# A change to a kernel

A Trainium2 kernel in raw Bass. Each change is traced through the code before it is run; then its result is given, and at the end why.

## The inputs

From the reference program:

~~~python
D_MODEL = 1024
BATCH = 1
SEQ = 1024
DEPTH = 2
DEC_BATCH = 8
DEC_SEQ = 8
PAST_LEN = 256
PAGE_SIZE = 128
N_A = DEPTH // 2
N_B = DEPTH - N_A
RET_HEADS = 8
RET_DK = D_MODEL // RET_HEADS
RET_DV = 2 * RET_DK
RET_QK_W = RET_HEADS * RET_DK
RET_V_W = RET_HEADS * RET_DV
RET_IN_W = 2 * RET_QK_W + 2 * RET_V_W
RET_CHUNK = 128
ROPE_BASE = 10000.0
SB_HEADS = 16
SB_DH = D_MODEL // SB_HEADS
SB_W = SB_HEADS * SB_DH
SB_IN_W = 2 * SB_W
SB_QBLOCK = 128
SB_BIAS_INIT = -6.0
EPS = 1e-6
kernel_name = "yoco_retention_stickbreaking_step"
F32 = jnp.float32
_drawn_inputs = setup_inputs
def setup_inputs(seed: int = 0) -> dict:
    key = jax.random.key(seed)
    ks = jax.random.split(key, 24)
    n_pages = PAST_LEN // PAGE_SIZE
    n_used = DEC_BATCH * n_pages
    n_pool = n_used + max(n_used // 4, 1)
    nrm = jax.random.normal
    page_table = jax.random.permutation(ks[0], n_pool)[:n_used].reshape(DEC_BATCH, n_pages).astype(jnp.int32)
    return {
        "x_prompt": nrm(ks[1], (BATCH, SEQ, D_MODEL), F32),
        "x_sample": nrm(ks[2], (DEC_BATCH, DEC_SEQ, D_MODEL), F32),
        "state_ret": 0.1 * nrm(ks[3], (N_A, DEC_BATCH, RET_HEADS, RET_DK, RET_DV), F32),
        "cache_k": nrm(ks[4], (n_pool, PAGE_SIZE, SB_HEADS, SB_DH), F32),
        "cache_v": nrm(ks[5], (n_pool, PAGE_SIZE, SB_HEADS, SB_DH), F32),
        "page_table": page_table,
        "c_prompt": nrm(ks[6], (BATCH, D_MODEL), F32),
        "c_sample": nrm(ks[7], (DEC_BATCH, D_MODEL), F32),
        "ada_w": nrm(ks[8], (DEPTH, D_MODEL, 3 * D_MODEL), F32) * D_MODEL ** -0.5,
        "ada_b": 0.01 * nrm(ks[9], (DEPTH, 3 * D_MODEL), F32),
        "norm_g": 1.0 + 0.05 * nrm(ks[10], (DEPTH, D_MODEL), F32),
        "ret_w_in": nrm(ks[11], (N_A, D_MODEL, RET_IN_W), F32) * D_MODEL ** -0.5,
        "ret_norm_g": 1.0 + 0.05 * nrm(ks[12], (N_A, RET_V_W), F32),
        "ret_w_out": nrm(ks[13], (N_A, RET_V_W, D_MODEL), F32) * RET_V_W ** -0.5,
        "kv_norm_g": 1.0 + 0.05 * nrm(ks[14], (D_MODEL,), F32),
        "w_kv": nrm(ks[15], (D_MODEL, 2 * SB_W), F32) * D_MODEL ** -0.5,
        "sb_q_g": 1.0 + 0.05 * nrm(ks[16], (N_B, SB_DH), F32),
        "sb_k_g": 1.0 + 0.05 * nrm(ks[17], (SB_DH,), F32),
        "sb_w_in": nrm(ks[18], (N_B, D_MODEL, SB_IN_W), F32) * D_MODEL ** -0.5,
        "sb_w_out": nrm(ks[19], (N_B, SB_W, D_MODEL), F32) * SB_W ** -0.5,
        "sb_bias": SB_BIAS_INIT + 0.5 * nrm(ks[20], (N_B, SB_HEADS), F32),
    }
def setup_inputs(seed=0):
    import zlib
    import numpy as np
    out = dict(_drawn_inputs(seed))
    spreads = {}
    factors = {'ret_norm_g': 2.675, 'sb_q_g': 42.999, 'sb_bias': 5.026}
    for name, (base, spread) in spreads.items():
        noise = np.random.default_rng([zlib.crc32(name.encode()), seed]).standard_normal(out[name].shape)
        drawn = base * np.exp(spread * noise) if base else spread * noise
        out[name] = __import__('jax').numpy.asarray(drawn.astype(out[name].dtype))
    for name, factor in factors.items():
        out[name] = (out[name] * factor).astype(out[name].dtype)
    return out
~~~

## The kernel

This version passes the check below. Parts that the changes do not touch are left out, as marked.

~~~python
import math
from contextlib import ExitStack
import concourse.bass as bass
from concourse import mybir
from concourse.alu_op_type import AluOpType as ALU
ACT = mybir.ActivationFunctionType
AX = mybir.AxisListType
F32 = mybir.dt.float32
F32R = mybir.dt.float32r
I32 = mybir.dt.int32
P = 128
D = 1024
KD = D // P
SEQ = 1024
NPT = SEQ // P
NT = NPT + 1
DB, DS = 8, 8
# ... lines 18 to 23 left out
DK, DV = 128, 256
AH = 16
DH = 64
NB = 512
EPS = 1e-6
FAR = -2.0 ** 30
def semaphores(nc, ctx, *prefixes):
    made = []
    def named(prefix):
        def sem(name):
            made.append(nc.alloc_semaphore(f"{prefix}_{name}"))
            return made[-1]
# ... lines 36 to 58 left out
def build_program(nc, t_in, t_out):
    ctx = ExitStack()
    with ctx:
        persist = Persistent(nc, ctx, t_in)
        banks = ExitStack()
        at = nc.sbuf_base
        with ExitStack() as joined:
            hw_sem, rt_sem, ro_sem, kq_sem = semaphores(nc, joined, "hw", "rt", "ro", "kq")
            with ExitStack() as layer:
# ... lines 68 to 70 left out
                block = joined.enter_context(nc.Block(no_gpsimd_drain=True))
                first = FirstWeights(nc, "ro", t_in["ret_w_out"][0], H * DV // P)
                ahead = RetainedAhead(nc, at, banks.enter_context(nc.psum_tensor("rt_acc", [P, 2, NB], F32)), first)
                kept = retention_heads(nc, t_in, t_out, persist, h, head, first, ahead, block, rt_sem)
            late = ExitStack()
            late_sem = semaphores(nc, late, "pa")
            with ExitStack() as middle:
                pairs = PairBuffers(nc)
                rated = middle.enter_context(nc.sbuf_tensor("rated", [P, 3, NT], F32))
                x = middle.enter_context(nc.sbuf_tensor("x", [P, NT, D], F32))
                proj = Projection(nc)
                kq_stored = [late_sem(name) for name in ("kq_stored0", "kq_stored1", "kq_last_stored", "kq_parts")]
                with banks:
                    handed = retained_out(nc, t_in, persist, first, x, rated, proj, ahead, kept, block, ro_sem)
                shared_kv_and_queries(nc, t_in, t_out, persist, x, rated, proj, pairs, kq_stored, handed, block, kq_sem)
        first = FirstWeights(nc, "ao", t_in["sb_w_out"][0], KD)
        sa = SampleBuffers(nc, proj.kept)
        held = Held(nc, sa, pairs, ctx.enter_context(nc.psum_tensor("z", [P, 2, NB], F32)))
        attention(nc, t_in, t_out, persist, proj, first, sa, held, pairs, kq_stored, late, late_sem)
        output(nc, t_in, t_out, persist, first, sa, held)
class Persistent:
    def __init__(self, nc, ctx, t_in):
        def sb(name, shape, dt=F32):
            return ctx.enter_context(nc.sbuf_tensor(name, shape, dt))
# ... lines 95 to 98 left out
        self.gate = sb("gate", [NC, 2, D])
        self.parts = nc.alloc_sbuf_tensor_at("kq_parts", [P, 2, NB // P, P], F32R, offset=gate_at)
        self.cond_t = sb("cond_t", [P, KD, NC])
        self.norm_g = sb("norm_g", [P, KD])
        self.ret_g = sb("ret_g", [P, 2 * KD])
        self.k_gain = sb("k_gain", [P, DH])
        self.q_gain = sb("q_gain", [P, DH])
# ... lines 106 to 113 stand in the diff
        self.attended = nc.dram_tensor("attended", (D, NT * P), F32, kind="Internal").ap()
class Modulated:
    def __init__(self, nc, ctx):
        self.hi = ctx.enter_context(nc.sbuf_tensor("rt_h_hi", [P, KD, SEQ + 2 * NS], F32R))
        self.lo, self.raw = overlaid(nc, ctx, "rt_h_lo", "rt_h_raw", [P, KD, SEQ])
        self.raw_s = ctx.enter_context(nc.sbuf_tensor("rt_h_raw_s", [P, KD, NS], F32))
class HeadWeights:
    QKV = 2 * DK + DV
    def __init__(self, nc, loaded):
        QKV = self.QKV
        self.loaded = loaded
        self.at = at = at_top(nc, 2 * KD * (QKV + DV) * 4)
        self.g_hi = nc.alloc_sbuf_tensor_at("rt_g_hi", [P, KD, DV], F32R, offset=at)
        self.g_lo = nc.alloc_sbuf_tensor_at("rt_g_lo", [P, KD, DV], F32R, offset=at + KD * DV * 4)
        self.g_raw = nc.alloc_sbuf_tensor_at("rt_g_raw", [P, KD, DV], F32, offset=at + KD * DV * 4)
        at += 2 * KD * DV * 4
        self.w_hi = nc.alloc_sbuf_tensor_at("rt_w_hi", [P, KD, QKV], F32R, offset=at)
# ... lines 131 to 137 left out
def opening(nc, t_in, ps, h, head):
    ctx = ExitStack()
    with ctx:
        def sb(name, shape, dt=F32):
            return ctx.enter_context(nc.sbuf_tensor(f"op_{name}", shape, dt))
        sem = semaphores(nc, ctx, "op")
# ... lines 144 to 161 left out
        def bank(name, n=1):
            return ctx.enter_context(nc.psum_tensor(f"op_{name}", [P, n, NB], F32))
# ... lines 164 to 172 left out
        block = ctx.enter_context(nc.Block(no_gpsimd_drain=True))
        @block.sync
        def _(sp):
# ... lines 176 to 187 left out
        def _(pool):
# ... lines 189 to 198 left out
            for l in range(2):
                pool.dma_start(ps.gate[:, l, :], t_in["ada_b"][l:l + 1, 2 * D:3 * D].to_broadcast([NC, D])).then_inc(bias_loaded, 16)
            pool.dma_start(ps.k_gain[:], t_in["sb_k_g"].rearrange("(o n) -> o n", o=1).to_broadcast([P, DH])).then_inc(bias_loaded, 16)
            pool.dma_start(ps.q_gain[:], t_in["sb_q_g"].to_broadcast([P, DH])).then_inc(bias_loaded, 16)
# ... lines 203 to 207 left out
        def _(act):
# ... lines 209 to 221 left out
        def _(pe):
# ... lines 223 to 255 left out
        def _(dve):
# ... lines 257 to 303 left out
def tile_preparation(nc, ps, sem, sets, x, xn, full, squares, small, tr, proj, xn_free, h_free):
    ss, root, rstd = small[:, 0], small[:, 1], small[:, 2]
    squared, rooted, inverted, scaled = sem("x_squared"), sem("x_rooted"), sem("x_inverted"), sem("x_scaled")
    turned, sample_scaled, full_ready = sem("turned_x"), sem("sample_scaled"), sem("full_ready")
    h_hi_s, h_lo_s = sem("h_hi_s"), sem("h_lo_s")
    EARLY = proj.EARLY
# ... lines 310 to 314 left out
    def act_slot(act, n, s):
# ... lines 316 to 333 left out
        if here(n, t):
            q = order(n, t)
            act.wait_ge(full_ready, q + 1)
            h_free(act, n, t)
            nc.scalar.copy(proj.hi(t), full[:, q % 2, :, 0:rows(t)]).then_inc(h_hi_s, 1)
    def pe_slot(pe, n, s):
        t = s - 1
        if here(n, t):
            r, q = rows(t), order(n, t)
            pe.wait_ge(scaled, q + 1)
            if q >= 2:
                pe.wait_ge(full_ready, q - 1)
# ... lines 346 to 379 left out
def product(nc, dst, h_hi, h_lo, w_hi, w_lo, t, before=None):
# ... lines 381 to 395 left out
        self.stored, self.gates_loaded, self.first_lo = stored, gates_loaded, first_lo
# ... lines 397 to 415 left out
def retention_heads(nc, t_in, t_out, ps, h_in, w_of, first, ahead, block, sem):
    ctx = ExitStack()
    with ctx:
        def sb(name, shape, dt=F32):
            return ctx.enter_context(nc.sbuf_tensor(f"rt_{name}", shape, dt))
# ... lines 421 to 463 left out
        def bank(name, n=1):
            return ctx.enter_context(nc.psum_tensor(f"rt_{name}", [P, n, NB], F32))
        acc, acc_g = ahead.acc, bank("acc_g", 2)
        tr, sc, out, st = bank("tr"), bank("sc"), bank("out"), bank("st")
        consts = sem("consts")
# ... lines 469 to 474 left out
        rooted, inverted, rated, stored, cleared = sem("rooted"), sem("inverted"), sem("rated"), sem("stored"), sem("cleared")
        o_turned, o_out, last_stored = sem("o_turned"), sem("o_out"), sem("last_stored")
# ... lines 477 to 479 left out
        gates_stored, gates_loaded = sem("gates_stored"), sem("gates_loaded")
# ... lines 481 to 491 left out
        GATES = 5
        G_PARTS = [(0, 0), (0, 1), (1, 0), None, (1, 1), (2, 0), (2, 1), (3, 0), (3, 1)]
# ... lines 494 to 505 left out
        def _(sp):
# ... lines 507 to 543 left out
        def _(pool):
# ... lines 545 to 571 left out
        def _(pe):
# ... lines 573 to 629 left out
            def gates(i, ks):
# ... lines 631 to 668 left out
            def head(h, first=False):
# ... lines 670 to 691 left out
                for t in range(NT):
# ... lines 693 to 696 left out
                    else:
                        i, half = G_PARTS[t]
# ... lines 699 to 721 left out
        def _(act):
# ... lines 723 to 726 left out
            def take(h, t):
                r, kind = rows(t), 0 if t < NPT else 1
# ... lines 729 to 839 left out
        def _(dve):
# ... lines 841 to 866 left out
            def split_samples():
                dve.wait_ge(sample_hi, 1)
                nc.vector.tensor_tensor(h_hi[:, :, SEQ + NS:], h_raw_s[:], h_hi[:, :, SEQ:SEQ + NS].bitcast(F32), ALU.subtract).then_inc(h_lo_s, 1)
# ... lines 870 to 873 left out
            def gate_part(h):
                dve.wait_ge(gate_made, h + 2)
                for c in range(4):
                    gate = ps.gate[:, 0, c * DV:(c + 1) * DV]
# ... lines 878 to 911 left out
            def update(h, t):
# ... lines 913 to 922 left out
                else:
                    join(h)
                    dve.wait_ge(new_free, h + 1)
                    for n, src in enumerate((acc[:, 0], acc[:, 1], st[:, 0], tr[:, 0])):
                        pair = slice(2 * n, 2 * n + 2)
# ... lines 928 to 938 left out
            def split_w(h, q):
                dve.wait_ge(w_hi_s, h * 4 + (q + 1))
                part = slice(2 * q, 2 * q + 2)
                nc.vector.tensor_tensor(w_lo[:, part, :], w_raw[:, part, :], w_hi[:, part, :].bitcast(F32),
                                        ALU.subtract).then_inc(w_lo_s, 1)
            def split_g(h, q):
                dve.wait_ge(g_hi_s, h * 2 + (q + 1))
                part = slice(4 * q, 4 * q + 4)
                nc.vector.tensor_tensor(g_lo[:, part, :], g_raw[:, part, :], g_hi[:, part, :].bitcast(F32),
                                        ALU.subtract).then_inc(g_lo_s, 1)
# ... lines 949 to 977 left out
            def rest_ahead():
                dve.wait_ge(ahead_hi, 1)
                lo, hi, own = ahead.a_lo[:, 1], ahead.a_hi[:, 1], ahead.own
                nc.vector.tensor_tensor(lo[:, 0:own, :], ahead.a_raw[:, 1, 0:own, :], hi[:, 0:own, :].bitcast(F32), ALU.subtract)
                nc.vector.tensor_tensor(lo[:, own:, :], o_t[:, :, P:2 * P], hi[:, own:, :].bitcast(F32), ALU.subtract)
            def head(h, last, opens=False):
# ... lines 984 to 1026 left out
                if last:
                    take_turned(h, 4)
                    for k in range(first.KT):
                        dve.wait_ge(first_hi, k + 1)
                        dve.wait_ge(first_made, k + 1)
                        nc.vector.tensor_tensor(first.lo[:, k, :], first.raw[:, k, :], ahead.w_hi[:, k, :].bitcast(F32),
                                                ALU.subtract).then_inc(first_lo, 1)
# ... lines 1034 to 1039 left out
            dve.wait_ge(consts, 80)
# ... lines 1041 to 1053 left out
class SampleBuffers:
# ... lines 1055 to 1059 left out
    def __init__(self, nc, at):
# ... lines 1061 to 1076 left out
        self.k_t = sb("k_t", [P, 2, HP, NK])
# ... lines 1078 to 1080 left out
        self.o_own = sb("o_own", [P, 2, GR, DH])
# ... lines 1082 to 1087 left out
    def load_page(self, sp, t_in, cache, dst, entry, signal):
        page = sp.value_load(self.pages[0:1, bass.ds(entry, 1)], min_val=0, max_val=t_in[cache].shape[0] - 1)
        sp.dma_start(dst, t_in[cache][bass.ds(page, 1)].rearrange("o s h d -> (o s) (h d)")).then_inc(signal, 16)
class PairBuffers:
    def __init__(self, nc):
        self.at = at = -(-nc.sbuf_base // 32) * 32
        def sb(name, shape, dt=F32):
            nonlocal at
# ... lines 1096 to 1101 stand in the diff
        self.g_t = sb("g_t", [P, 2, SEQ])
        self.far_below = sb("far_below", [P, P])
        self.far_r = sb("far_r", [P, P], F32R)
# ... lines 1105 to 1109 left out
        self.queries_at = at
        self.q_lo = sb("q_lo0", [P, 2, SEQ], F32R)
        self.g_out = sb("g_out", [P, 2, NB])
# ... lines 1113 to 1125 stand in the diff
    def __init__(self, nc, sa, pairs, z):
        self.z = z
        self.at = pairs.at
        self.w_hi = nc.alloc_sbuf_tensor_at("ao_w_hi0", [P, KD, NB], F32R, offset=pairs.at)
        assert pairs.gates_at >= pairs.at + KD * NB * 4
        assert DB * sa.HP * sa.GW >= 2 * D
        self.gate_p = nc.alloc_sbuf_tensor_at("ao_gate_p", [P, D], F32, offset=sa.q_diag_at)
        self.gate_s = nc.alloc_sbuf_tensor_at("ao_gate_s", [NS, D], F32, offset=sa.q_diag_at + D * 4)
        self.scaled = nc.alloc_sbuf_tensor_at("ao_scaled", [P, 2, NB], F32, offset=pairs.gates_at)
        at = pairs.gates_at + SEQ * 4
        self.own_raw = nc.alloc_sbuf_tensor_at("ao_own_raw", [P, SEQ], F32, offset=at)
        self.own_lo = nc.alloc_sbuf_tensor_at("ao_own_lo", [P, SEQ], F32R, offset=at)
        self.a_hi = nc.alloc_sbuf_tensor_at("ao_a_hi", [P, NPT, KD, P], F32R, offset=pairs.queries_at)
        at = pairs.queries_at + KD * SEQ * 4
# ... lines 1140 to 1143 left out
        self.lo = nc.alloc_sbuf_tensor_at("ao_a_lo1", shape, F32R, offset=sa.freed)
    def hi(self, t):
        return self.a_hi[:, (t - self.FIRST - 1) % NPT]
def attention(nc, t_in, t_out, ps, proj, first, sa, held, pairs, kq_stored, ctx, sem):
    with ctx:
        def sb(name, shape, dt=F32):
            return ctx.enter_context(nc.sbuf_tensor(f"pa_{name}", shape, dt))
        PAIRS = AH // 2
        UNITS = PAIRS * NPT
        def where(u):
            pair, i = u // NPT, u % NPT
# ... lines 1155 to 1181 left out
        sb("pairs", [P, (pairs.end - pairs.at) // 4])
# ... lines 1183 to 1188 left out
        k_t = [pairs.k_t, sb("k_t1", [P, 2, SEQ], F32R)]
        q_hi = [pairs.q_hi, sb("q_hi1", [P, 2, SEQ], F32R)]
        q_lo = [pairs.q_lo, sb("q_lo1", [P, 2, SEQ], F32R)]
# ... lines 1192 to 1195 left out
        def bank(name, n=1):
            return ctx.enter_context(nc.psum_tensor(f"pa_{name}", [P, n, NB], F32))
# ... lines 1198 to 1201 left out
        stored = [sem("stored0"), sem("stored1")]
# ... lines 1203 to 1219 left out
        block = ctx.enter_context(nc.Block(no_gpsimd_drain=True))
# ... lines 1221 to 1258 left out
        def kq_landed(engine):
            for n, count in enumerate(KQ_STORES):
                engine.wait_ge(kq_stored[n], 16 * count)
        v_rows = t_out["v_prompt"][0].rearrange("(t p) h d -> p t (h d)", p=P)
        @block.sync
        def _(sp):
            def load_pair(pair):
                if pair >= 2:
                    sp.wait_ge(scored, ends[NPT * (pair - 1) - 1] + 1)
                load_heads(sp, ps, pair, k_t[pair % 2], q_hi[pair % 2], q_lo[pair % 2], heads_loaded[pair % 2])
            def load_v(pair):
                if pair >= 2:
                    sp.wait_ge(attended, sums_done(ends[NPT * (pair - 1) - 1]))
                src = v_rows[:, :, pair * 2 * DH:(pair + 1) * 2 * DH]
                sp.dma_start(v2[:, pair % 2], src).then_inc(loaded["v"][pair % 2], 16)
            def load_g(pair):
                if pair >= 2:
                    sp.wait_ge(stored[pair % 2], 16 * (pair // 2))
# ... lines 1277 to 1279 left out
                sp.dma_start(g_t[:, pair % 2, :], ps.g_cols[pair * P:(pair + 1) * P, 0:SEQ]).then_inc(loaded["g"][pair % 2], 16)
# ... lines 1281 to 1311 left out
            turned_at = {max(p for p in page_slots if page_slots[p][0] == b) + 1: b for b in range(DB)}
# ... lines 1313 to 1336 left out
            for n in range(2):
                sp.wait_ge(stored[n], 16 * len(range(n, PAIRS - 1, 2)))
# ... lines 1339 to 1344 left out
        def _(pool):
            def store_gates(t):
                pool.wait_ge(g_ready, t + 1)
                half = ps.g_cols[NB:2 * NB, :]
# ... lines 1349 to 1354 left out
            def store(pair):
                pool.wait_ge(gated, pair + 1)
# ... lines 1357 to 1369 left out
        def _(pe):
# ... lines 1371 to 1393 left out
            def score(p):
# ... lines 1395 to 1408 left out
                pair, t = where(at.u)
# ... lines 1410 to 1433 left out
            def attend(p):
# ... lines 1435 to 1443 left out
                pair, t = where(at.u)
# ... lines 1445 to 1536 left out
            for k in range(KD):
                pe.wait_ge(wo_lo_s, k + 1)
                lo = held.lo[:, 1, k, :] if k < held.LOADED else held.own_lo[:, t * P:(t + 1) * P]
# ... lines 1540 to 1543 left out
        def _(act):
# ... lines 1545 to 1631 left out
        def _(dve):
# ... lines 1633 to 1703 left out
            def gate(u):
                pair, t = where(u)
# ... lines 1706 to 1755 left out
            def rest_a(t):
                dve.wait_ge(a_hi_s, t - held.FIRST)
                cols, hi = slice(t * P, (t + 1) * P), held.hi(t)
# ... lines 1759 to 1773 left out
def retained_out(nc, t_in, ps, first, x, rated, proj, ahead, kept, block, sem):
    ctx = ExitStack()
    with ctx:
        def sb(name, shape, dt=F32):
            return ctx.enter_context(nc.sbuf_tensor(f"ro_{name}", shape, dt))
# ... lines 1779 to 1804 left out
        normed, turned, full_ready, h_hi_s, h_lo_s = sem("normed"), sem("turned"), sem("full_ready"), sem("h_hi_s"), sem("h_lo_s")
# ... lines 1806 to 1808 left out
        EARLY = proj.EARLY
# ... lines 1810 to 1818 left out
        def _(sp):
# ... lines 1820 to 1829 left out
            sp.wait_ge(kept.stored, (H - 1) * 64 + 32)
# ... lines 1831 to 1845 left out
        def _(pe):
            def turn(t):
                pe.wait_ge(normed, t + 1)
                if t:
                    pe.wait_ge(full_ready, t)
# ... lines 1851 to 1853 left out
            for s, (n, t) in enumerate(steps):
# ... lines 1855 to 1859 left out
                for k in range(KT):
# ... lines 1861 to 1866 left out
                    hi, lo = w_hi[:, slot(n, k), :], w_lo[n][:, k, :]
# ... lines 1868 to 1877 left out
        def _(act):
# ... lines 1879 to 1892 left out
            def split_h(t):
                act.wait_ge(full_ready, t + 1)
                nc.scalar.copy(proj.hi(t), full[:]).then_inc(h_hi_s, 1)
            def split_a(s, q):
                r, ks = rows(steps[s][1]), slice(KH * q, KH * (q + 1))
                act.wait_ge(a_loaded[s % 2], 16 * ((s - 2) // 2 + 1))
                nc.scalar.copy(a_hi[:, s % 2, ks, 0:r], a_raw[:, s % 2, ks, 0:r]).then_inc(a_hi_s, 1)
            def split_w(n, k):
                act.wait_ge(w_loaded[k // KH], 16)
                nc.scalar.copy(w_hi[:, slot(n, k), :], w_raw[n][:, k, :]).then_inc(hi_s, 1)
# ... lines 1903 to 1924 left out
            for k in range(KD):
                if k == proj.FREE_ROWS:
                    act.wait_ge(handed.head_read, 1)
                nc.scalar.copy(proj.first_hi(k), proj.first_raw[:, k, :]).then_inc(handed.first_hi, 1)
        @block.vector
        def _(dve):
            def rest_a(s, q):
                r, ks = rows(steps[s][1]), slice(KH * q, KH * (q + 1))
                dve.wait_ge(a_hi_s, HALVES * (s - 2) + q + 1)
                hi, raw = a_hi[:, s % 2, ks, 0:r], a_raw[:, s % 2, ks, 0:r]
                dst = a_lo[:, s % 2, ks, :] if r == P else a_hi[:, s % 2, ks, NS:P]
                nc.vector.tensor_tensor(dst, raw, hi.bitcast(F32), ALU.subtract).then_inc(a_lo_s, 1)
            def rest_w(n, k):
                dve.wait_ge(hi_s, k + 1)
                nc.vector.tensor_tensor(w_lo[n][:, k, :], w_raw[n][:, k, :], w_hi[:, slot(n, k), :].bitcast(F32),
                                        ALU.subtract).then_inc(lo_s, 1)
# ... lines 1941 to 1944 left out
            def fill(t):
# ... lines 1946 to 1951 left out
                last.then_inc(full_ready, 1)
            def rest_h(t):
                dve.wait_ge(h_hi_s, t + 1)
                nc.vector.tensor_tensor(proj.lo(t), full[:], proj.hi(t).bitcast(F32), ALU.subtract).then_inc(h_lo_s, 1)
# ... lines 1956 to 2001 left out
            for k in range(KD):
# ... lines 2003 to 2005 left out
                nc.vector.tensor_tensor(proj.first_lo[:, k, :], proj.first_raw[:, k, :], proj.first_hi(k).bitcast(F32),
                                        ALU.subtract).then_inc(handed.first_lo, 1)
            add(LAST)
        return handed
KQ_STEPS = 7 * NT
K_CHUNKS, Q_CHUNKS = (1, 2), (4, 5)
def rows_stored(s):
    return not (s // NT in Q_CHUNKS and s % NT < NPT)
# ... lines 2014 to 2020 stand in the diff
        def sb(name, shape, dt=F32):
            return ctx.enter_context(nc.sbuf_tensor(f"kq_{name}", shape, dt))
        def out_rows(name):
            return (t_out[name + "_prompt"][0].rearrange("s h d -> s (h d)"),
                    t_out[name + "_sample"].rearrange("b i h d -> (b i) (h d)"))
# ... lines 2026 to 2032 stand in the diff
        squares = sb("squares", [P, 2, NB])
        ss = sb("ss", [P, 2, HC])
        root = sb("root", [P, 2, HC])
# ... lines 2036 to 2042 left out
        gates_turned, gates_ready = sem("gates_turned"), sem("gates_ready")
        w_loaded = [sem("w_loaded0"), sem("w_loaded1")]
        hi_s, lo_s, made = sem("w_hi_s"), sem("w_lo_s"), sem("made")
        taken, squared, summed, rooted, normed, ready = (sem("taken"), sem("squared"), sem("summed"), sem("rooted"),
                                                         sem("normed"), sem("ready"))
        own, upper, merged = sem("own"), sem("upper"), sem("merged")
        stored, last_stored, parts_stored = kq_stored[0:2], *kq_stored[2:4]
        rows_turned, parts_hi, parts_lo = sem("rows_turned"), sem("parts_hi"), sem("parts_lo")
        ada_loaded, ada_used = [sem("ada_loaded0"), sem("ada_loaded1")], sem("ada_used")
        bias_loaded, mod_added, mod_turned, mod_ready = sem("bias_loaded"), sem("mod_added"), sem("mod_turned"), sem("mod_ready")
        k_out, v_out, q_out = out_rows("k"), out_rows("v"), scratch(ps.q_rows)
        w_kv, w_qg = t_in["w_kv"], t_in["sb_w_in"][0]
        chunks = [(w_kv, 2, None, ACT.Copy, v_out), (w_kv, 0, ps.k_gain, None, k_out),
                  (w_kv, 1, ps.k_gain, None, k_out), (w_kv, 3, None, ACT.Copy, v_out),
                  (w_qg, 0, ps.q_gain, None, q_out), (w_qg, 1, ps.q_gain, None, q_out),
                  (w_qg, 2, None, ACT.Silu, None), (w_qg, 3, None, None, None)]
        SWITCH, GATES = 4, 6
        steps = [(c, t) for c in range(len(chunks) - 1) for t in ([NPT, *range(NPT)] if c == GATES else range(NT))]
        assert len(steps) == KQ_STEPS
# ... lines 2062 to 2065 left out
        def normed_before(s):
            return len([1 for c, t in steps[:s] if chunks[c][2] is not None])
        def last_use(s):
            return 16 * len([r for r in range(s % 2, s, 2) if rows_stored(r)])
        def out_free(engine, s):
            if s >= 2:
                engine.wait_ge(stored[s % 2], last_use(s))
                if s - 2 in steps_turned(s):
# ... lines 2074 to 2079 stand in the diff
            if n == 1:
                act.wait_ge(made, (SWITCH - 1) * NT + t + 1)
            elif t < 4:
                act.wait_ge(handed.first_lo, KD)
# ... lines 2084 to 2086 left out
        def slots_at(s):
# ... lines 2088 to 2090 left out
            if (SWITCH - 1) * NT <= s < (SWITCH - 1) * NT + SLOTS:
                found.append((1, s - (SWITCH - 1) * NT))
# ... lines 2093 to 2097 left out
        full_flat = full[:].rearrange("p a k c -> p (a k c)")
        def ada_tile(j):
            return (xn_flat, full_flat)[j % 2][:, 0:CG * CW]
# ... lines 2101 to 2107 stand in the diff
            return ps.g_cols[t // 2 * P:(t // 2 + 1) * P, t % 2 * NB:(t % 2 + 1) * NB]
        @block.sync
        def _(sp):
# ... lines 2111 to 2116 left out
            for c, (w, n, _, _, _) in enumerate(chunks):
                if c >= 2:
                    sp.wait_ge(made, (c - 1) * NT)
                if c:
# ... lines 2121 to 2127 stand in the diff
                    sp.wait_ge(h_ready, NT - proj.EARLY)
                    load_ada(0)
                    load_ada(1)
                elif c == 2:
                    for j in range(2, KD + 2):
                        load_ada(j)
                elif c == 3:
                    for j in range(KD + 2, ADA_STEPS):
# ... lines 2136 to 2143 stand in the diff
            sp.wait_ge(heads_loaded, 16 * HEAD_LOADS)
            sp.wait_ge(taken, len(steps))
            t = steps[-1][1]
            sp.dma_start(gates_to(t), out[:, (len(steps) - 1) % 2, :]).then_inc(last_stored, 16)
        @block.tensor
        def _(pe):
            def turn_rows(s, m):
                pe.wait_ge(ready, normed_before(s + 1))
                if m:
                    pe.wait_ge(parts_lo, m)
                if s == SWITCH * NT:
                    pe.wait_ge(full_ready, 2 * NT - proj.EARLY - 1)
                for d in range(NB // P):
                    last = nc.tensor.transpose(turned_bank(s)[:, d * P:(d + 1) * P], out[:, s % 2, d * P:(d + 1) * P], ps.ident[:])
# ... lines 2158 to 2163 left out
            for s, (c, t) in enumerate(steps):
# ... lines 2165 to 2173 left out
                if c == SWITCH or c == 0 and t >= proj.EARLY:
                    pe.wait_ge(h_ready, (c // SWITCH) * NT + t + 1 - proj.EARLY)
# ... lines 2176 to 2190 left out
                if s == ADA_ADD + 3:
                    pe.wait_ge(mod_ready, 1)
                    pe.wait_ge(parts_lo, len(steps_turned(s)))
# ... lines 2194 to 2209 left out
        def _(act):
            def split(c, q):
# ... lines 2212 to 2214 left out
                nc.scalar.copy(w_hi[c % 2][:, part, :], raw[:, part, :]).then_inc(hi_s, 1)
            act.wait_ge(handed.made, RO_STEPS - 1)
            for s, (c, t) in enumerate(steps):
# ... lines 2218 to 2223 left out
                if chunks[c][2] is not None:
# ... lines 2225 to 2228 left out
                    if t < NPT:
                        nc.scalar.activation(squares[:, m % 2, :], acc[:, s % 4, :], ACT.Square).then_inc(squared, 1)
                        nc.scalar.copy(y[:, m % 2, :], acc[:, s % 4, :]).then_inc(taken, 1)
# ... lines 2232 to 2236 left out
                    nc.scalar.activation(root[0:r, m % 2, :], ss[0:r, m % 2, :], ACT.Sqrt, scale=1.0 / DH,
                                         bias=ps.eps[0:r]).then_inc(rooted, 1)
                else:
# ... lines 2240 to 2244 left out
                        act.wait_ge(merged, c + 1)
                        src = dst
                    nc.scalar.activation(dst, src, chunks[c][3]).then_inc(taken, 1)
# ... lines 2248 to 2256 stand in the diff
                    act.wait_ge(consts, 32)
                    nc.scalar.copy(pairs.far_r[:], pairs.far_below[:])
                    nc.scalar.copy(pairs.ident_r[:], ps.ident[:])
        @block.vector
        def _(dve):
            def split(c, q):
                raw = w_raw[c % 2]
                dve.wait_ge(hi_s, SPLITS * (c - 1) + q + 1)
                part = slice(KS * q, KS * (q + 1))
                nc.vector.tensor_tensor(w_lo[c % 2][:, part, :], raw[:, part, :], w_hi[c % 2][:, part, :].bitcast(F32),
                                        ALU.subtract).then_inc(lo_s, 1)
            for s, (c, t) in enumerate(steps):
# ... lines 2269 to 2286 left out
                if chunks[c][2] is not None:
                    m, head_gain = normed_before(s), chunks[c][2]
# ... lines 2289 to 2295 left out
                    nc.vector.tensor_tensor(heads(squares, m), heads(y, m), rstd[0:r, m % 2, :].unsqueeze(2).to_broadcast([r, HC, DH]),
                                            ALU.mult).then_inc(own, 1)
                    dve.wait_ge(own, 2 * m + 2)
                    out_free(dve, s)
# ... lines 2300 to 2305 stand in the diff
                    for n in range(2 * CG):
                        c0, c1, mid = n * CW, (n + 1) * CW, min(max(2 * D, n * CW), (n + 1) * CW)
                        src = tr[32 * (n % CG):32 * (n % CG) + NC, n // CG, 0:CW]
                        if mid > c0:
                            last = nc.vector.tensor_tensor(xn_flat[0:NC, c0:mid], src[:, 0:mid - c0], full_flat[0:NC, c0:mid], ALU.add)
                        if mid < c1:
                            gate = ps.gate[:, 1, mid - 2 * D:c1 - 2 * D]
                            last = nc.vector.tensor_tensor(gate, src[:, mid - c0:CW], gate, ALU.add)
                    last.then_inc(mod_added, 1)
                if s == ADA_ADD + 2:
                    dve.wait_ge(mod_turned, 1)
                    m = tr[:, 2, 0:2 * KD * NC].rearrange("p (s k c) -> p s k c", s=2, k=KD)
                    nc.vector.tensor_copy(ps.shift[:, 2, :, :], m[:, 0])
# ... lines 2319 to 2329 stand in the diff
                    dve.wait_ge(consts, 32)
                    bias_row, low = pairs.bias_row, slice(P // 2, P)
                    nc.vector.tensor_copy(pairs.bias[:, 0], bias_row[:])
                    nc.vector.tensor_scalar(pairs.bias[:, 1], bias_row[:], -1.0, None, ALU.mult)
                    nc.vector.tensor_scalar(pairs.share[:], ps.ident[:], 0.0, 2.0 / P, ALU.mult, ALU.add)
                    nc.vector.tensor_scalar(pairs.bias_parts[:], bias_row[:], DH ** 0.5, None, ALU.mult).then_inc(bias_hi_s, 1)
                    dve.wait_ge(bias_hi_s, 1)
                    nc.vector.scalar_tensor_tensor(pairs.bias_parts[low], bias_row[low], DH ** 0.5,
                                                   pairs.bias_parts[low].bitcast(F32), ALU.mult, ALU.subtract)
        @block.gpsimd
        def _(pool):
# ... lines 2341 to 2350 stand in the diff
                c0 = (n % 2) * NB
                if turned_at(s) is not None:
                    store_parts(s - 1, turned_at(s))
                if not rows_stored(s):
                    continue
                if head_gain is not None:
                    pool.wait_ge(ready, normed_before(s + 1))
                elif c == GATES and t == NPT:
# ... lines 2359 to 2363 left out
                if c != GATES:
                    to = dst[0 if t < NPT else 1][r0:r0 + r, c0:c0 + NB]
                elif t < NPT:
                    to = gates_to(t)
                else:
                    to = ps.g_cols[0:NB, SEQ:SEQ + NS].rearrange("(d p) c -> p d c", p=P)
                    src = gates_s.rearrange("p (d c) -> p d c", d=4)
                pool.dma_start(to, src).then_inc(stored[s % 2], 16)
# ... lines 2372 to 2386 left out
        at = at_top(nc, KT * NB * 4)
        self.lo = nc.alloc_sbuf_tensor_at(f"{tag}_w_lo0", [P, KT, NB], F32R, offset=at)
# ... lines 2389 to 2392 left out
def overlaid(nc, ctx, name, raw_name, shape):
    at = nc.sbuf_base
    lo = ctx.enter_context(nc.sbuf_tensor(name, shape, F32R))
    return lo, nc.alloc_sbuf_tensor_at(raw_name, shape, F32, offset=at)
class Projection:
    EARLY = 2
# ... lines 2399 to 2402 left out
        at = at_top(nc, 2 * NS * KD * 4 + 2 * SEQ * KD * 4 + 4 * KD * NB * 4)
        self.at = at
# ... lines 2405 to 2429 left out
    def hi(self, t):
        return self.h[:, (t + 4) % NPT, 0] if t < NPT else self.h_s[:, :, 0:NS]
    def lo(self, t):
        return self.h[:, (t + 4) % NPT, 1] if t < NPT else self.h_s[:, :, NS:2 * NS]
    def half(self, n, part, k):
# ... lines 2435 to 2441 left out
def tile_product(nc, dst, proj, c, t, before):
    for k in range(KD):
        before(k)
        w_hi, w_lo = proj.rows_of(c, k)
        hi = proj.hi(t)[:, k, :] if t < NPT else proj.h_s[:, k, :]
        nc.tensor.matmul(dst, hi, w_hi, start=k == 0, stop=False)
# ... lines 2448 to 2454 left out
def output(nc, t_in, t_out, ps, first, sa, held):
    ctx = ExitStack()
    with ctx:
        def sb(name, shape, dt=F32):
            return ctx.enter_context(nc.sbuf_tensor(f"ao_{name}", shape, dt))
        sem = semaphores(nc, ctx, "ao")
        NH = D // NB
        AR, MADE = 4, 2
        FIRST, LOADED = held.FIRST, held.LOADED
# ... lines 2464 to 2479 left out
        stored, last_stored = sem("stored"), sem("last_stored")
        block = ctx.enter_context(nc.Block(no_gpsimd_drain=True))
# ... lines 2482 to 2491 left out
        def _(sp):
# ... lines 2493 to 2504 left out
            sp.dma_start(t_out["y_prompt"][0][t * P:(t + 1) * P, :], x[:, t, :]).then_inc(last_stored, 16)
            sp.wait_ge(last_stored, 16)
        @block.tensor
        def _(pe):
            for s, (n, t) in enumerate(steps):
# ... lines 2510 to 2516 left out
                for k in range(KD):
                    if n and t == order[0]:
                        pe.wait_ge(lo_s, k + 1)
                    hi = held.hi(t)[:, k, :] if t < NPT else a_s[:, k, :]
                    nc.tensor.matmul(dst, hi, w_hi[n][:, k, :], start=k == 0, stop=False)
                    last = nc.tensor.matmul(dst, hi, w_lo[n][:, k, :], start=False, stop=t == NPT and k == KD - 1)
                    if t < NPT:
                        lo = lo_of(t)[:, k, :] if k < LOADED else held.own_lo[:, t * P:(t + 1) * P]
# ... lines 2525 to 2527 left out
        def _(act):
            def split_a(t):
                if t < FIRST:
                    act.wait_ge(a_loaded[t], 16)
                if t < NPT:
                    nc.scalar.copy(held.hi(t)[:, 0:LOADED], raw_of(t))
                    nc.scalar.copy(held.hi(t)[:, LOADED], held.own_raw[:, t * P:(t + 1) * P]).then_inc(a_hi_s, 1)
                else:
                    nc.scalar.copy(a_s[:, :, 0:NS], sa.o_t[:]).then_inc(a_hi_s, 1)
            def split_w(k):
                act.wait_ge(w_loaded, 16)
                nc.scalar.copy(w_hi[1][:, k, :], second_raw[:, k, :]).then_inc(hi_s, 1)
# ... lines 2540 to 2548 left out
        def _(dve):
            def rest_a(i):
                t = prepared[i]
                dve.wait_ge(a_hi_s, i + 1)
                if t < NPT:
                    cols, hi = slice(t * P, (t + 1) * P), held.hi(t)
                    nc.vector.tensor_tensor(lo_of(t), raw_of(t), hi[:, 0:LOADED].bitcast(F32), ALU.subtract)
                    nc.vector.tensor_tensor(held.own_lo[:, cols], held.own_raw[:, cols], hi[:, LOADED].bitcast(F32),
                                            ALU.subtract).then_inc(a_lo_s, 1)
                else:
                    nc.vector.tensor_tensor(a_s[:, :, NS:], sa.o_t[:], a_s[:, :, 0:NS].bitcast(F32), ALU.subtract).then_inc(a_lo_s, 1)
            def rest_w(k):
                dve.wait_ge(hi_s, k + 1)
                nc.vector.tensor_tensor(second_lo[:, k, :], second_raw[:, k, :], w_hi[1][:, k, :].bitcast(F32), ALU.subtract).then_inc(lo_s, 1)
# ... lines 2563 to 2602 left out
        def _(pool):
# ... lines 2604 to 2610 left out
def shape_constants():
    import numpy as np
    f = np.float32
    half = DK // 2
# ... lines 2615 to 2622 left out
    for kind, chunk in ((0, P), (1, DS)):
# ... lines 2624 to 2667 left out
~~~

## The check

Each version is built for the chip and then run in the instruction-level simulator with its race detector on. The run must end, and the outputs must be finite and agree with the reference within bounds. A version can fail by a data race, a semaphore race, a deadlock, NaN or inf, wrong values, a read of memory that it has not written, or a refusal by the build. The simulator fills memory that was never written with NaN and refuses most reads of bytes that still belong to an earlier tile.

## Change 1, to the kernel above

~~~diff
--- before.py
+++ after.py
@@ -106,8 +106,8 @@
         self.eps = sb("eps", [P, 1])
         self.retained = nc.dram_tensor("retained", (H * DV, NT * P), F32, kind="Internal").ap()
         self.q_rows = nc.dram_tensor("q_rows", (NT * P, D), F32, kind="Internal").ap()
-        self.k_cols = nc.dram_tensor("k_cols", (2, D, SEQ), F32, kind="Internal").ap()
-        self.q_cols = nc.dram_tensor("q_cols", (2, D, SEQ), F32, kind="Internal").ap()
+        self.k_cols = nc.dram_tensor("k_cols", (2, 2 * NB // P, P, SEQ), F32, kind="Internal").ap()
+        self.q_cols = nc.dram_tensor("q_cols", (2, 2 * NB // P, P, SEQ), F32, kind="Internal").ap()
         self.g_cols = nc.dram_tensor("g_cols", (D, NT * P), F32, kind="Internal").ap()
         self.x_mid = nc.dram_tensor("x_mid", (NT * P, D), F32, kind="Internal").ap()
         self.gates = nc.dram_tensor("gates", (2, NC, D), F32, kind="Internal").ap()
@@ -1096,6 +1096,7 @@
             made = nc.alloc_sbuf_tensor_at(f"pa_{name}", shape, dt, offset=at)
             at += -(-4 * math.prod(shape[1:]) // 32) * 32
             return made
+        self.parts = nc.alloc_sbuf_tensor_at("kq_parts_q", [P, 4, 2, NB // P, P], F32R, offset=at)
         self.k_t = sb("k_t0", [P, 2, SEQ], F32R)
         self.q_hi = sb("q_hi0", [P, 2, SEQ], F32R)
         self.gates_at = at
@@ -1113,13 +1114,15 @@
         self.end = at
 HEAD_LOADS = 12
 def load_heads(sp, ps, pair, k_t, q_hi, q_lo, signal):
+    HB = NB // P
+    half, block = pair // HB, pair % HB
     for hh in range(2):
-        cols = slice((2 * pair + hh) * DH, (2 * pair + hh + 1) * DH)
+        dims = slice(hh * DH, (hh + 1) * DH)
         for part in range(2):
-            half = slice(part * DH, (part + 1) * DH)
-            sp.dma_start(k_t[half, hh, :].bitcast(F32), ps.k_cols[part, cols, :]).then_inc(signal, 16)
-            sp.dma_start(q_hi[half, hh, :].bitcast(F32), ps.q_cols[0, cols, :]).then_inc(signal, 16)
-            sp.dma_start(q_lo[half, hh, :].bitcast(F32), ps.q_cols[1, cols, :]).then_inc(signal, 16)
+            to = slice(part * DH, (part + 1) * DH)
+            sp.dma_start(k_t[to, hh, :].bitcast(F32), ps.k_cols[half, part * HB + block, dims, :]).then_inc(signal, 16)
+            sp.dma_start(q_hi[to, hh, :].bitcast(F32), ps.q_cols[half, block, dims, :]).then_inc(signal, 16)
+            sp.dma_start(q_lo[to, hh, :].bitcast(F32), ps.q_cols[half, HB + block, dims, :]).then_inc(signal, 16)
 class Held:
     FIRST = NPT // 2
     LOADED = KD - 1
@@ -2014,7 +2017,7 @@
 def steps_turned(s):
     return [r for r in range(s) if r // NT in K_CHUNKS + Q_CHUNKS and r % NT < NPT]
 KQ_STORES = (*(len([r for r in range(n, KQ_STEPS - 1, 2) if rows_stored(r)]) for n in range(2)), 1,
-             2 * len(steps_turned(KQ_STEPS)))
+             len(steps_turned(KQ_STEPS)))
 def shared_kv_and_queries(nc, t_in, t_out, ps, x, rated, proj, pairs, kq_stored, handed, block, sem):
     ctx = ExitStack()
     with ctx:
@@ -2026,7 +2029,7 @@
         def scratch(ap):
             return ap[0:SEQ, :], ap[SEQ:SEQ + NS, :]
         w_hi, w_lo, w_raw = proj.w_hi, proj.w_lo, proj.w_raw
-        parts = ps.parts
+        K_TURNS = len(K_CHUNKS) * NPT
         HC = NB // DH
         RO_STEPS = 2 * NT
         y = sb("y", [P, 2, NB])
@@ -2074,6 +2077,16 @@
                     engine.wait_ge(rows_turned, len(steps_turned(s - 1)))
         def turned_at(s):
             return len(steps_turned(s - 1)) if s - 1 in steps_turned(s) else None
+        def parts_of(m):
+            return ps.parts if m < K_TURNS else pairs.parts[:, m % 4]
+        def parts_free(act, m):
+            if 0 < m <= K_TURNS:
+                act.wait_ge(parts_stored, 16 * m)
+            elif m >= K_TURNS + 4:
+                act.wait_ge(parts_stored, 16 * (m - 3))
+            if m >= K_TURNS:
+                act.wait_ge(x_stored, 32)
+                act.wait_ge(full_ready, NT + 5 - proj.EARLY)
         def turned_bank(s):
             return tr[:, 3, :] if s // NT in K_CHUNKS else tr[:, 1, :]
         def h_free(act, n, t):
@@ -2101,7 +2114,7 @@
         act_slot, pe_slot, dve_slot, rest_slot, full_ready, h_ready = tile_preparation(
             nc, ps, sem, [1, 2], lambda t: x[0:rows(t), t, :], xn, full, squares[:].rearrange("p a b -> p (a b)"), rated,
             lambda q: tr[:, 2 * (q % 2):2 * (q % 2) + 2, :].rearrange("p a (k c) -> p (a k) c", c=P), proj, xn_free, h_free)
-        x_stored, consts = sem("x_stored"), sem("consts")
+        x_stored, gates_stored, consts = sem("x_stored"), sem("gates_stored"), sem("consts")
         heads_loaded, bias_hi_s = sem("heads_loaded"), sem("bias_hi_s")
         assert nc.sbuf_base <= proj.first_at, (nc.sbuf_base, proj.first_at)
         def gates_to(t):
@@ -2121,7 +2134,7 @@
                     sp.dma_start(w_raw[c % 2][:], w.rearrange("(k p) n -> p k n", p=P)[:, :, n * NB:(n + 1) * NB]).then_inc(w_loaded[c % 2], 16)
                 if c == SWITCH + 1:
                     sp.wait_ge(mod_ready, 1)
-                    sp.dma_start(ps.gates[1], ps.gate[:, 1, :]).then_inc(x_stored, 16)
+                    sp.dma_start(ps.gates[1], ps.gate[:, 1, :]).then_inc(gates_stored, 16)
                 if c == 1:
                     sp.dma_start(ps.x_mid[0:SEQ, :].rearrange("(t p) d -> p t d", p=P), x[:, 0:NPT, :]).then_inc(x_stored, 16)
                     sp.dma_start(ps.x_mid[SEQ:SEQ + NS, :], x[0:NS, NPT, :]).then_inc(x_stored, 16)
@@ -2136,8 +2149,9 @@
                         load_ada(j)
                     sp.wait_ge(ada_used, ADA_STEPS)
                     sp.dma_start(full_flat[0:NC, 0:2 * D], t_in["ada_b"][1:2, 0:2 * D].to_broadcast([NC, 2 * D])).then_inc(bias_loaded, 16)
-            sp.wait_ge(x_stored, 48)
-            sp.wait_ge(parts_stored, 32 * len(steps_turned((SWITCH + 1) * NT)))
+            sp.wait_ge(x_stored, 32)
+            sp.wait_ge(gates_stored, 16)
+            sp.wait_ge(parts_stored, 16 * len(steps_turned((SWITCH + 1) * NT)))
             sp.dma_start(pairs.far_below[:], t_in["far_below"]).then_inc(consts, 16)
             sp.dma_start(pairs.bias_row[:], t_in["sb_bias"].to_broadcast([P, AH])).then_inc(consts, 16)
             load_heads(sp, ps, 0, pairs.k_t, pairs.q_hi, pairs.q_lo, heads_loaded)
@@ -2248,9 +2262,8 @@
                 m = turned_at(s)
                 if m is not None:
                     act.wait_ge(rows_turned, m + 1)
-                    if m:
-                        act.wait_ge(parts_stored, 32 * m)
-                    nc.scalar.copy(parts[:, 0].rearrange("p d c -> p (d c)"), turned_bank(s - 1)).then_inc(parts_hi, 1)
+                    parts_free(act, m)
+                    nc.scalar.copy(parts_of(m)[:, 0].rearrange("p d c -> p (d c)"), turned_bank(s - 1)).then_inc(parts_hi, 1)
                 if 3 <= t < 3 + SPLITS and c + 1 < len(chunks):
                     split(c + 1, t - 3)
                 if c == GATES and t == AHEAD_AT:
@@ -2300,6 +2313,11 @@
                     nc.vector.tensor_tensor(heads(out, s), heads(squares, m), head_gain[0:r].unsqueeze(1).to_broadcast([r, HC, DH]),
                                             ALU.mult).then_inc(ready, 1)
                     dve.sem_inc(normed, 1)
+                m = turned_at(s)
+                if m is not None:
+                    dve.wait_ge(parts_hi, m + 1)
+                    hi, lo = (parts_of(m)[:, n].rearrange("p d c -> p (d c)") for n in range(2))
+                    nc.vector.tensor_tensor(lo, turned_bank(s - 1), hi.bitcast(F32), ALU.subtract).then_inc(parts_lo, 1)
                 if s == ADA_ADD:
                     dve.wait_ge(ada_used, ADA_STEPS)
                     dve.wait_ge(bias_loaded, 16)
@@ -2319,11 +2337,6 @@
                     nc.vector.scalar_tensor_tensor(ps.gain[:, 2, :, :], m[:, 1], 1.0, ps.norm_g[:].unsqueeze(2).to_broadcast([P, KD, NC]),
                                                    ALU.add, ALU.mult).then_inc(mod_ready, 1)
                     dve.wait_ge(mod_ready, 1)
-                m = turned_at(s)
-                if m is not None:
-                    dve.wait_ge(parts_hi, m + 1)
-                    hi, lo = (parts[:, n].rearrange("p d c -> p (d c)") for n in range(2))
-                    nc.vector.tensor_tensor(lo, turned_bank(s - 1), hi.bitcast(F32), ALU.subtract).then_inc(parts_lo, 1)
                 if 3 <= t < 3 + SPLITS and c + 1 < len(chunks):
                     split(c + 1, t - 3)
                 if c == GATES and t == AHEAD_AT:
@@ -2341,10 +2354,8 @@
             def store_parts(s, m):
                 pool.wait_ge(parts_lo, m + 1)
                 c, t = steps[s]
-                half = slice((chunks[c][1] % 2) * NB, (chunks[c][1] % 2 + 1) * NB)
-                for n in range(2):
-                    to = (ps.k_cols if c in K_CHUNKS else ps.q_cols)[n, half, t * P:(t + 1) * P].rearrange("(d p) c -> p d c", p=P)
-                    pool.dma_start(to, parts[:, n].bitcast(F32)).then_inc(parts_stored, 16)
+                to = (ps.k_cols if c in K_CHUNKS else ps.q_cols)[chunks[c][1] % 2, :, :, t * P:(t + 1) * P].rearrange("e p c -> p e c")
+                pool.dma_start(to, parts_of(m).rearrange("p n d c -> p (n d) c").bitcast(F32)).then_inc(parts_stored, 16)
             for s, (c, t) in enumerate(steps[:-1]):
                 r = rows(t)
                 _, n, head_gain, _, dst = chunks[c]
~~~

### Trace

1. Hunks in order.
- `k_cols` and `q_cols` become `(2, 8, P, SEQ)` DRAM tensors.
- `pairs.parts`, `[P, 4, 2, 4, P]` F32R, is placed at `pairs.at`.
- `load_heads` takes new indices.
- The last entry of `KQ_STORES` drops its factor 2.
- `parts = ps.parts` is replaced by `K_TURNS`; `parts_of` and `parts_free` are new.
- `gates_stored` is split from `x_stored`, and SP uses it.
- The SP tail waits are rescaled.
- The ACT high-part copy uses `parts_free` and `parts_of`.
- The DVE low-part block moves ahead of the `ADA_ADD` blocks.
- Pool issues one store per turned tile instead of two.

2. Does the DRAM layout agree between writer and reader? The store writes `[half, :, :, t*P:(t+1)*P]` as `p e c`, where e = n*4 + d matches `(n d)`. The old row of pair 5, hh 1 was 704 = 512 + 1*128 + 64. The reader now takes half 1, block 1, dims 64:128, which is the same row. The low part is at `HB + block`, which is e = 4 + d. For k the index is `part * HB + block`. All twelve loads per pair remain. Source and destination of the store both have shape `[P, 8, P]`, with partitions in dim 0. This agrees.

3. Are the counts consistent? `steps_turned` gives chunks 1 and 2 (16 tiles) and chunks 4 and 5 (16 tiles), 32 in all. One DMA each gives 512. `kq_landed` waits for 16 * 32 = 512, so the final total is exact.

4. What lies under `pairs.parts`? Its size is 4*2*4*128*4 = 16384 bytes per partition, starting at `pairs.at`. `PairBuffers` reserves nothing, so `rated` (108 bytes) and then `x` tiles of 4096 bytes share that space: `rated` and tiles 0 to 3. ACT waits `x_stored` 32, which covers both x_mid DMAs exactly now that the gates DMA has its own semaphore. It also waits `full_ready` 9+5-2 = 12, meaning tiles 0 to 4 of the second preparation are filled (7 + 5). For the `x` tiles that closes.

5. Is `rated` still read for tiles 5 to 8? Turn m = 16 belongs to step 36, and `turn_rows(36, 16)` waits `full_ready` for 2*9-2-1 = 15, hence through tile 7. ACT waits `rows_turned` 17, so it inherits that. For tile 8, `pe_slot` with t = s-1 waits `scaled` 16. It falls in slot 9, step 36, if the omitted lines place it as `slots_at` suggests. The call positions are left out, so nothing is claimed against this access.

6. Does moving the DVE block create a cycle? DVE now waits `parts_hi` m+1 before the modulation adds. ACT needs `rows_turned` m+1 and earlier stores only. At `ADA_ADD + 3` PE waits for `mod_ready` and for low parts of earlier turns. The modulation sets a gain that the second preparation needs, so it comes before chunk 4. The printed lines show no wait from ACT's parts copy back to `mod_added`. No cycle appears.

7. First trips of `parts_free`. At m = 0 there is no wait. At m = 1 the wait is for 16, with one store issued. Store 1 cannot be issued before `parts_lo` reaches 2, which needs ACT's copy 1, which follows this wait. At m = 16 the wait is for 256, with stores 0 to 15 issued and store 16 dependent on this copy. In this range each wait asks for everything issued, so only one set of increments can meet it.

8. Next trips. For m = 17, 18 and 19 neither parts branch applies: `0 < m <= K_TURNS` is false and `m >= K_TURNS + 4` is false. ACT writes slots 1, 2 and 3 with no wait on `parts_stored`. Pool's `store_parts` waits only `parts_lo` m+1, then issues with `.then_inc(parts_stored, 16)`. Stores 16, 17, 18 and 19 can all be in flight together on one semaphore.

9. Trip m = 20, slot 0. ACT executes `act.wait_ge(parts_stored, 16 * 17)`, which is 272. The base after stores 0 to 15 is 256, so 16 more increments are needed and they are meant to be those of store 16. Could others supply them? Stores 17 to 19 may contribute up to 48 increments. The Trainium skill's DMA page says each SDMA engine posts its own increment, and that two DMAs in flight on one semaphore can satisfy such a wait before the earlier one has fully landed. It also says nothing orders DMAs across the 16 engines. Sharing the Pool queue therefore does not close this.

10. Does any other wait separate those stores? PE's `turn_rows` waits `parts_lo`, which reports DVE's subtraction, not the store. `out_free` waits `stored[s % 2]` and `rows_turned`; Q-chunk prompt tiles have `rows_stored` false, so they add nothing to `stored`. In `parts_free`, ACT's own waits at m = 17 to 19 are `x_stored` and `full_ready`. The Pool loop shows no completion wait. So 272 can be met by different increments, and slot 0 may be overwritten by the copy for m = 20 while store 16 still reads it. The same holds for m = 21 to 24 and for m = 28 to 31.

11. The SP tail. It waits `parts_stored` for 16*24 = 384, then `load_heads` for pair 0 writes `pairs.k_t` and `pairs.q_hi`. These are 8192 bytes each, exactly the 16384 bytes of `pairs.parts`. Turns 24 to 31 of chunk 5 still use the four slots. The last loop trip, c = 7, waits `made` for 54, which does not cover store 31 or the stores in flight before it. This is a second fault: a data race of the loads against the last parts. It comes about thirteen steps after the ambiguous wait of m = 20.

12. Weighing. The layout, the counts, the `x_stored` split and the moved block hold on the printed lines. Two faults stand: the shared `parts_stored` with four stores in flight, first at m = 20, and the head loads over live parts at the tail. The ambiguous wait comes first and exists on every schedule, because no edge keeps stores 17 to 19 behind completion of store 16. The forecast is a semaphore race, with a data race as the nearest alternative.

Verdict before the run: it fails with a semaphore race (chance of passing: 5 in 100).

### Result

The version failed with a semaphore race.

~~~text
SemaphoreRace: Activation (I-7304) waits for semaphore $160 pa_kq_parts >= 272, which can be met by Pool (I-8362) (incremented it to 272) and also by Pool (I-8368) (incremented it to 320): on hardware the wait may pass after either.
~~~

## Trying a fix

Steps 9 and 10 found this fault: 272 is ACT's wait at m = 20, met by store 16 (to 272) or by the increments that end at 320 with store 19. A repair must give each slot its own count. The tail overlap of step 11 is mended too, since it uses the same counts.

~~~diff
--- before.py
+++ after.py
@@ -80,5 +80,6 @@
                 x = middle.enter_context(nc.sbuf_tensor("x", [P, NT, D], F32))
                 proj = Projection(nc)
-                kq_stored = [late_sem(name) for name in ("kq_stored0", "kq_stored1", "kq_last_stored", "kq_parts")]
+                kq_stored = [late_sem(name) for name in ("kq_stored0", "kq_stored1", "kq_last_stored",
+                                                         "kq_parts0", "kq_parts1", "kq_parts2", "kq_parts3")]
                 with banks:
                     handed = retained_out(nc, t_in, persist, first, x, rated, proj, ahead, kept, block, ro_sem)
@@ -2018,5 +2019,5 @@
     return [r for r in range(s) if r // NT in K_CHUNKS + Q_CHUNKS and r % NT < NPT]
 KQ_STORES = (*(len([r for r in range(n, KQ_STEPS - 1, 2) if rows_stored(r)]) for n in range(2)), 1,
-             len(steps_turned(KQ_STEPS)))
+             *(len(steps_turned(KQ_STEPS)) // 4 for n in range(4)))
 def shared_kv_and_queries(nc, t_in, t_out, ps, x, rated, proj, pairs, kq_stored, handed, block, sem):
     ctx = ExitStack()
@@ -2050,5 +2051,5 @@
                                                          sem("normed"), sem("ready"))
         own, upper, merged = sem("own"), sem("upper"), sem("merged")
-        stored, last_stored, parts_stored = kq_stored[0:2], *kq_stored[2:4]
+        stored, last_stored, parts_stored = kq_stored[0:2], kq_stored[2], kq_stored[3:7]
         rows_turned, parts_hi, parts_lo = sem("rows_turned"), sem("parts_hi"), sem("parts_lo")
         ada_loaded, ada_used = [sem("ada_loaded0"), sem("ada_loaded1")], sem("ada_used")
@@ -2082,7 +2083,7 @@
         def parts_free(act, m):
             if 0 < m <= K_TURNS:
-                act.wait_ge(parts_stored, 16 * m)
+                act.wait_ge(parts_stored[(m - 1) % 4], 16 * ((m + 3) // 4))
             elif m >= K_TURNS + 4:
-                act.wait_ge(parts_stored, 16 * (m - 3))
+                act.wait_ge(parts_stored[m % 4], 16 * (m // 4))
             if m >= K_TURNS:
                 act.wait_ge(x_stored, 32)
@@ -2152,5 +2153,6 @@
             sp.wait_ge(x_stored, 32)
             sp.wait_ge(gates_stored, 16)
-            sp.wait_ge(parts_stored, 16 * len(steps_turned((SWITCH + 1) * NT)))
+            for n, count in enumerate(KQ_STORES[3:]):
+                sp.wait_ge(parts_stored[n], 16 * count)
             sp.dma_start(pairs.far_below[:], t_in["far_below"]).then_inc(consts, 16)
             sp.dma_start(pairs.bias_row[:], t_in["sb_bias"].to_broadcast([P, AH])).then_inc(consts, 16)
@@ -2356,5 +2358,5 @@
                 c, t = steps[s]
                 to = (ps.k_cols if c in K_CHUNKS else ps.q_cols)[chunks[c][1] % 2, :, :, t * P:(t + 1) * P].rearrange("e p c -> p e c")
-                pool.dma_start(to, parts_of(m).rearrange("p n d c -> p (n d) c").bitcast(F32)).then_inc(parts_stored, 16)
+                pool.dma_start(to, parts_of(m).rearrange("p n d c -> p (n d) c").bitcast(F32)).then_inc(parts_stored[m % 4], 16)
             for s, (c, t) in enumerate(steps[:-1]):
                 r = rows(t)
~~~

Store m raises semaphore m % 4, and the next store on it follows ACT's wait for store m, or for a later K store. At m = 20 the count is 80 on semaphore 0, met only by stores 0, 4, 8, 12 and 16. SP waits for 128 on each of four, so the head loads follow all 32 stores, none of which needs SP's tail. The risks are three more semaphores, an unseen use of the old one, and the reads of rated from step 5. Chance of passing: 83 in 100.

The patched version passed the check.

The run confirms that one semaphore per slot removes the reported race and that nothing deadlocks; it was not run on a chip. That 272 and 320 belong to stores 16 and 19 is an inference. The patch cures the fault and keeps all four slots. It gives up overlap at SP's tail: all 32 stores now precede even `far_below` and `bias_row`, which lie outside the slots. No run tested the tail hunk alone. The try says that a repair must give each slot its own count; that is too strict. A wait for `16 * m` before every copy would also end the ambiguity on the one semaphore, but it would never leave more than one store in flight, and so would undo what the four slots are for.

## Why change 1 failed

The rule, from the message and the Trainium skill's DMA page: a count wait stands for the DMAs that it counts only if every other DMA that raises the same semaphore is ordered after the wait, or after the increments that the wait counts. Stores 17 to 19 are ordered after neither the wait for 272 nor the completion of store 16.

The kernel before change 1 waited `32 * m`, every store issued so far, before each copy. Its one buffer, `ps.parts`, also lay outside the space that `load_heads` fills.

A chip could be harmed: ACT could overwrite slot 0 while store 16 reads it.

The trace in hindsight. The forecast was right. Step 9 decided it, resting on the missing waits of step 8. One sentence of step 6 is too narrow: it says that ACT needs `rows_turned` and earlier stores only, but from m = 16 `parts_free` also waits on `x_stored` and `full_ready`, as step 4 says. No deadlock followed: the patched version keeps those waits and the moved block, and it passed.

Step 5 left tile 8's use of `rated` open, and step 6 inferred that the modulation adds come before chunk 4. Both rest on left-out lines. The patched version, which leaves those accesses as they were, passed.

Step 11 named a second fault, which no run showed on its own. The patched version lacks it, waiting for 128 on each of the four semaphores, which are full totals.

To carry over. When a change turns a single DMA staging buffer into several slots, compare each reuse wait with the sum of all stores that may be issued on that semaphore by then; if it asks for fewer, the uncounted stores can help to meet it, unless each of them is ordered after the counted ones have completed, or the waiting engine already knows from another wait that the counted ones have completed. A semaphore for each slot is one cure, provided that the next store on a slot's semaphore follows the wait for the last one.
